# A change to a kernel

A Trainium2 kernel in raw Bass. Each change is traced through the code before it is run; then its result is given, and at the end why.

## The inputs

From the reference program:

~~~python
D_MODEL = 1024
BATCH = 1
SEQ = 1024
DEPTH = 1
DEC_BATCH = 1
DEC_SEQ = 32
PAST_LEN = 512
CHUNK = 64
D_MIX = D_MODEL
D_CONV = D_MIX // 2
CONV_W = 3
N_HEADS = 8
HEAD_DIM = (D_MIX - D_CONV) // N_HEADS
N_KV_HEADS = 2
GROUP = N_HEADS // N_KV_HEADS
IDX_HEADS = 8
IDX_DIM = 64
TOPK_MAX = 256
Q_BLOCK = 128
N_MEM = 256
MEM_HEADS = 4
MEM_HEAD_DIM = D_MODEL // MEM_HEADS
D_FF = 2816
ALPHA = (2.0 * DEPTH) ** 0.25
BETA = (8.0 * DEPTH) ** -0.25
LN_EPS = 1e-5
MIX_SPLITS = (D_CONV, D_CONV, D_CONV, N_HEADS * HEAD_DIM, N_KV_HEADS * HEAD_DIM,
              N_KV_HEADS * HEAD_DIM, IDX_HEADS * IDX_DIM, IDX_DIM, IDX_HEADS)
D_MIX_IN = sum(MIX_SPLITS)
kernel_name = "hybrid_conv_dsa_streaming_step"
_drawn_inputs = setup_inputs
def setup_inputs(seed: int = 0) -> dict:
    key = jax.random.key(seed)
    ks = iter(jax.random.split(key, 40))
    f32 = jnp.float32
    def nrm(shape, scale=1.0):
        return jax.random.normal(next(ks), shape, f32) * scale
    def gain():
        return 1.0 + nrm((DEPTH, D_MODEL), 0.05)
    def bias():
        return nrm((DEPTH, D_MODEL), 0.02)
    return {
        "x_prompt": nrm((BATCH, SEQ, D_MODEL)),
        "x_sample": nrm((DEC_BATCH, DEC_SEQ, D_MODEL)),
        "cache_conv": nrm((DEPTH, DEC_BATCH, CONV_W - 1, D_CONV)),
        "cache_k": nrm((DEPTH, DEC_BATCH, PAST_LEN, N_KV_HEADS, HEAD_DIM)),
        "cache_v": nrm((DEPTH, DEC_BATCH, PAST_LEN, N_KV_HEADS, HEAD_DIM)),
        "cache_idx_k": nrm((DEPTH, DEC_BATCH, PAST_LEN, IDX_DIM)),
        "cache_mem_k": nrm((DEPTH, DEC_BATCH, N_MEM, MEM_HEADS, MEM_HEAD_DIM)),
        "cache_mem_v": nrm((DEPTH, DEC_BATCH, N_MEM, MEM_HEADS, MEM_HEAD_DIM)),
        "mem_prompt": nrm((BATCH, N_MEM, D_MODEL)),
        "ffn1_gate": nrm((DEPTH, D_MODEL, D_FF), D_MODEL ** -0.5),
        "ffn1_up": nrm((DEPTH, D_MODEL, D_FF), D_MODEL ** -0.5),
        "ffn1_down": nrm((DEPTH, D_FF, D_MODEL), BETA * D_FF ** -0.5),
        "ln1_g": gain(), "ln1_b": bias(),
        "w_mix_in": nrm((DEPTH, D_MODEL, D_MIX_IN), D_MODEL ** -0.5),
        "conv_w": nrm((DEPTH, CONV_W, D_CONV), CONV_W ** -0.5),
        "w_mix_out": nrm((DEPTH, D_MIX, D_MODEL), BETA * D_MIX ** -0.5),
        "ln2_g": gain(), "ln2_b": bias(),
        "w_mem_q": nrm((DEPTH, D_MODEL, MEM_HEADS * MEM_HEAD_DIM), D_MODEL ** -0.5),
        "w_mem_k": nrm((DEPTH, D_MODEL, MEM_HEADS * MEM_HEAD_DIM), D_MODEL ** -0.5),
        "w_mem_v": nrm((DEPTH, D_MODEL, MEM_HEADS * MEM_HEAD_DIM), D_MODEL ** -0.5),
        "w_mem_o": nrm((DEPTH, MEM_HEADS * MEM_HEAD_DIM, D_MODEL), BETA * D_MODEL ** -0.5),
        "ln3_g": gain(), "ln3_b": bias(),
        "ffn2_gate": nrm((DEPTH, D_MODEL, D_FF), D_MODEL ** -0.5),
        "ffn2_up": nrm((DEPTH, D_MODEL, D_FF), D_MODEL ** -0.5),
        "ffn2_down": nrm((DEPTH, D_FF, D_MODEL), BETA * D_FF ** -0.5),
        "ln4_g": gain(), "ln4_b": bias(),
    }
def setup_inputs(seed=0):
    import zlib
    import numpy as np
    out = dict(_drawn_inputs(seed))
    spreads = {}
    factors = {'ln2_b': 2.865, 'ln3_b': 2.827, 'ln4_b': 2.93}
    for name, (base, spread) in spreads.items():
        noise = np.random.default_rng([zlib.crc32(name.encode()), seed]).standard_normal(out[name].shape)
        drawn = base * np.exp(spread * noise) if base else spread * noise
        out[name] = __import__('jax').numpy.asarray(drawn.astype(out[name].dtype))
    for name, factor in factors.items():
        out[name] = (out[name] * factor).astype(out[name].dtype)
    return out
~~~

## The kernel

This version passes the check below. Parts that the changes do not touch are left out, as marked.

~~~python
from contextlib import ExitStack
import concourse.bass as bass
from concourse import mybir
F32 = mybir.dt.float32
F32R = mybir.dt.float32r
ALU = mybir.AluOpType
ACT = mybir.ActivationFunctionType
AX_X = mybir.AxisListType.X
P = 128
D = 1024
KD = D // P
F = 2816
SEQ = 1024
DEC = 32
PAST = 512
HALF = SEQ // 2
SKEYS = PAST + DEC
# ... lines 18 to 20 left out
N_MEM = 256
DCONV = 512
KC = DCONV // P
GC = HALF + DEC
# ... lines 25 to 36 left out
FFN_PARTS = [(0, 6), (6, 8), (14, 8)]
RING = 4
class Group:
    def __init__(self, index):
        self.index = index
        self.sample = index == 1
        self.cols = HALF + (DEC if self.sample else 0)
        self.tiles = [(128 * t, 128) for t in range(4)] + ([(HALF, DEC)] if self.sample else [])
        self.halves = [(0, 256), (256, self.cols - 256)]
# ... lines 46 to 48 left out
GROUPS = [Group(0), Group(1)]
# ... lines 50 to 92 left out
        self.p, self.tile, self.name, self.j, self.g, self.half = p, tile, name, j, g, half
        self.nk, self.rows = nk, rows
        self.slot = p % 2
        self.turn = p // 2
        self.col, self.w = (0, g.cols if g else N_MEM) if half is None else g.halves[half]
# ... lines 98 to 103 left out
        self.mid, self.end = [], []
        self.event = 0
        self.tell()
    def tell(self, which=0, after_norm=None, norm=None, kind="", f=0, part=0):
        self.which, self.after_norm, self.norm = which, after_norm, norm
        self.kind, self.f, self.part = kind, f, part
class Plan:
    def __init__(self):
        self.weights = []
        self.products = []
        self.segments = []
        self.events = 0
        self.hidden_done = {}
    def add(self, tile, name, j, g, half, nk, rows=P):
# ... lines 118 to 131 stand in the diff
                    pr.tell(**facts, **more)
                    made.append(pr)
            k += size
            whole += not halves
            if between and not halves and whole % 2 == 0:
                j = between.pop(0)
                self.weights.append((f"w_mem_{'kv'[j // KD]}", P * (j % KD), P, 0, KD))
                made.append(self.add(len(self.weights) - 1, "memkv", j, None, None, KD))
        return made
    def ffn(self, which, g, after_norm, norm, between=()):
        made = []
        for part, (f0, nf) in enumerate(FFN_PARTS):
# ... lines 144 to 151 stand in the diff
                    pr.event = self.events
                    self.hidden_done[which, g.index, part, pr.f, pr.half] = self.events
                    for half in (0, 1) if pr.half is None else ():
# ... lines 155 to 164 stand in the diff
    def square(self, name, weight, g, **facts):
        tiles = [((weight, P * j, P, 0), j, {}) for j in range(KD)]
        return self.stage(name, g, tiles, KD, lambda k: True, **facts)
def norm_strands(made, following, norm, alpha):
    last = [pr for pr in made if pr.half == 1][-4:]
# ... lines 170 to 192 left out
    for half in (0, 1):
        two = [pr for pr in made if pr.half == half][:2]
        for pr in two:
            pr.pair = True
def make_plan():
    plan = Plan()
    g0, g1 = GROUPS
    segments = plan.segments
    segments.append(("load", g0, []))
    def front(g, norm):
        ffn = plan.ffn(1, g, None, norm, list(range(2 * KD)) if g.index == 0 else [])
        tiles = [(("w_mix_in", c0, m, 0), j, dict(kind=kind, f=i)) for j, (kind, i, c0, m) in enumerate(MIX_TILES)]
        mix = plan.stage("mix", g, tiles, KD, lambda k: k < RING, after_norm=norm)
# ... lines 206 to 228 left out
        mix[14].end.append(("spill queries",))
        mix[15].mid.append(("sample keys",) if g.sample else ("next tokens",))
        places = [where for pr in mix[15:] for where in (pr.mid, pr.end)]
        jobs = idx_jobs(g)
        for a in range(len(jobs)):
# ... lines 234 to 246 stand in the diff
        memo = plan.square("memo", "w_mem_o", g, norm=norm + 1)
        memory_strands(memq, memo)
        ffn = plan.ffn(2, g, norm + 1, None)
        pair_up([pr for pr in ffn[:2 * RING]])
# ... lines 251 to 264 stand in the diff
    segments.append(("chain", g1, front(g1, 1)))
    segments.append(("att", g0, []))
    segments.append(("chain", g0, back(g0, 2)))
    segments.append(("att", g1, []))
    segments.append(("chain", g1, back(g1, 4)))
    seen = set()
    for pr in plan.products:
        pr.first = pr.tile not in seen
        seen.add(pr.tile)
    for pr in reversed(plan.products):
        pr.last = pr.tile in seen
# ... lines 276 to 278 left out
PLAN = make_plan()
NT = len(PLAN.weights)
MEMORY_UNITS = [(0, 0), (1, 0), (0, 1), (1, 1)]
# ... lines 282 to 288 left out
MEM_AT = len(load_tiles(GROUPS[0]))
LOAD_AT = {0: 0, 1: MEM_AT + N_MEM // P}
ATT_AT = {0: 0, 1: len(att_jobs(GROUPS[0]))}
IDX_AT = {0: 0, 1: len(idx_jobs(GROUPS[0]))}
# ... lines 293 to 298 stand in the diff
    return g.halves[h]
def encoder_step(nc, ins, outs):
    ctx = ExitStack()
    with ctx:
# ... lines 303 to 314 left out
        XH = place("XH", [P, KD, GC], F32R, r_xh)
        XL = place("XL", [P, KD, GC], F32R, r_xl)
        HH = place("HH", [P, KD, GC], F32R, r_hh)
        HL = place("HL", [P, KD, GC], F32R, r_hl)
        Y = place("Y", [P, KD, GC], F32, r_y)
# ... lines 320 to 330 left out
        KPA = place("KPA", [P, SEQ], F32, r_kpa)
        MH = place("MH", [P, KD, N_MEM], F32R, r_kpa)
        ML = place("ML", [P, KD, N_MEM], F32R, r_kpa + KD * N_MEM * 4)
        KPB = place("KPB", [P, SEQ], F32, region(SEQ * 4))
        KSA = place("KSA", [P, SKEYS], F32, region(SKEYS * 4))
        KSB = place("KSB", [P, SKEYS], F32, region(SKEYS * 4))
# ... lines 337 to 339 left out
        MKT = place("MKT", [P, KD, N_MEM], F32, region(KD * N_MEM * 4))
        MV = place("MV", [P, 2, D], F32, region(2 * D * 4))
        r_kip = region(SEQ * 4)
        KIP = place("KIP", [P, SEQ], F32, r_kip)
        CK = place("CK", [P, 4, 192], F32, r_kip)
        KIS = place("KIS", [P, SKEYS], F32, region(SKEYS * 4))
# ... lines 346 to 349 left out
        MVT = place("MVT", [P, KD, N_MEM], F32, r_sc)
# ... lines 351 to 354 left out
        YOUT = place("YOUT", [P, 2, D], F32, r_sc + 8192)
# ... lines 356 to 359 left out
        KVT = place("KVT", [P, 3, GC], F32, r_a)
# ... lines 361 to 366 left out
        XOUT = place("XOUT", [P, 2, D], F32, r_a)
        CSUM = place("CSUM", [P, GC], F32, r_b)
        QSUM = place("QSUM", [P, GC], F32, r_b + GC * 4)
        SQ = place("SQ", [P, 2, GC], F32, r_b + 2 * GC * 4)
# ... lines 371 to 375 left out
        GB = place("GB", [P, 2, D], F32, r_b)
# ... lines 377 to 381 left out
        MKTOK = place("MKTOK", [P, 2, D], F32, r_a + 8192)
        CMK = place("CMK", [P, 2, D], F32, r_a + 8192)
        ident = place("ident", [P, P], F32, region(512))
        MEAN1 = place("MEAN1", [P, P], F32, region(512))
        MEAN8 = place("MEAN8", [P, P], F32, region(512))
        PART1 = place("PART1", [P, P], F32R, region(512))
        LESS1 = place("LESS1", [P, P], F32R, region(512))
# ... lines 389 to 402 left out
        RSTD = place("RSTD", [P, 2], F32, region(32))
# ... lines 404 to 413 left out
        LIN = ctx.enter_context(nc.psum_tensor("LIN", [P, 2, 1024], F32))
        TR = ctx.enter_context(nc.psum_tensor("TR", [P, 2, 1024], F32))
# ... lines 416 to 420 left out
        def sem(name):
            return ctx.enter_context(nc.semaphore(name))
# ... lines 423 to 428 left out
        product_read = sems("product_read")
        pe_end, act_end, dve_end, pool_end = sem("pe_end"), sem("act_end"), sem("dve_end"), sem("pool_end")
        consts, masks = sem("consts"), sem("masks")
        moved, spilled = sem("moved"), sem("spilled")
        y_spilled, rest_spilled = sem("y_spilled"), sem("rest_spilled")
        queries_loaded = sems("queries_loaded", 4)
        xt_loaded = sems("xt_loaded", 4)
        xt_stored = sems("xt_stored")
        yt_loaded = sems("yt_loaded")
# ... lines 438 to 443 stand in the diff
        shift_done = sems("shift_done")
        first_centred = sems("first_centred")
# ... lines 446 to 460 left out
        var_ready, rstd_ready, xt_ready = sem("var_ready"), sem("rstd_ready"), sem("xt_ready")
# ... lines 462 to 527 left out
        def _(sp):
            for n, (name, c0, width, row, nk) in enumerate(PLAN.weights):
                if n >= 2:
                    sp.wait_ge(lo_split, n - 1)
                sp.dma_start(WRAW[:, n % 2, 0:nk, 0:width], weight[name][:, row:row + nk, c0:c0 + width])\
                    .then_inc(raw_loaded[n % 2], 16)
        @block.tensor
        def _(pe):
            def begin(s):
                if barriers(s):
                    pe.wait_ge(act_end, barriers(s))
                    pe.wait_ge(dve_end, barriers(s))
                    pe.wait_ge(pool_end, barriers(s))
            def linear(prs):
                for pr in prs:
                    if pr.first:
                        pe.wait_ge(lo_split, pr.tile + 1)
                    if pr.turn:
                        pe.wait_ge(product_read[pr.slot], pr.turn)
                lead = prs[0]
                hi, lo = (HH, HL) if lead.name in ("mixout", "memo") or lead.kind == "down" else (XH, XL)
                if lead.name == "memkv":
# ... lines 550 to 558 stand in the diff
                        middle(prs[1])
                    if lead.kind == "down" and lead.j == 0:
                        pe.wait_ge(hidden_lo, PLAN.hidden_done[lead.which, lead.g.index, lead.part, c, lead.half])
                    if lead.after_norm is not None and lead.pair:
                        low_wait(pe, lead.half, lead.after_norm, c)
# ... lines 564 to 590 left out
            def norm_step(norm, h, step):
                g = norm_group(norm)
                c0, w = half_norm(g, h)
# ... lines 594 to 671 left out
            def tokens(g, t):
# ... lines 673 to 680 left out
                pe.transpose(bank(k)[0:rows, 2 * P:2 * P + KIW], KVT[0:KIW, 0, col:col + rows],
                             ident[0:KIW, 0:KIW]).then_inc(tok_done, 1)
            def early(t):
                rows = GROUPS[0].tiles[t][1]
                pe.wait_ge(yt_loaded[t % 2], 16 * (t // 2 + 1))
                if t >= 2:
                    pe.wait_ge(fwd_read, t - 1)
# ... lines 688 to 702 stand in the diff
                k = IDX_AT[g.index] + a
                kmat = KISC if rows == DEC else KIC
                if a == 0:
                    pe.wait_ge(tok_read, TOK_AT[g.index] + len(g.tiles))
                pe.wait_ge(keys_lo, 1 if not g.sample else 3 if rows == DEC else 2)
# ... lines 708 to 715 left out
            def memory_turn(k):
# ... lines 717 to 721 left out
                src = MKT if k < 2 else MVT
# ... lines 723 to 776 left out
            def tokens_before(b):
                return min(b, MEM_AT) + max(0, b - LOAD_AT[1])
            current = [None]
            for s, (name, g, products) in enumerate(PLAN.segments):
                begin(s)
                current[0] = g
# ... lines 783 to 788 stand in the diff
                        to_feature(LOAD_AT[g.index] + t, P)
                elif name == "chain":
                    for prs in paired(products):
# ... lines 792 to 795 left out
                elif name == "att":
                    s0, o0 = ATT_AT[g.index], ATT_AT[g.index] // 4
                    jobs = att_jobs(g)
                    def scores(p):
# ... lines 800 to 804 left out
                        for k0 in range(0, keys, 512):
                            w = min(512, keys - k0)
                            for odd in range(2):
                                h, lo = 4 * kvg + hh + odd, 64 * odd
# ... lines 809 to 815 left out
                    def turn(a):
# ... lines 817 to 854 left out
        def _(act):
# ... lines 856 to 861 left out
            def move(dst, src):
                act.dma_start(dst, src).then_inc(moved, 16)
                moves[0] += 16
            def all_moved():
                act.wait_ge(moved, moves[0])
            def split_hi(n, after=None):
                if n >= NT:
                    return
                name, c0, width, row, nk = PLAN.weights[n]
                act.wait_ge(raw_loaded[n % 2], (n // 2) * 16 + 16)
                if after is not None:
                    act.wait_ge(product, after.p + 1)
                act.activation(WH[:, n % RING, 0:nk, 0:width], WRAW[:, n % 2, 0:nk, 0:width], ACT.Copy).then_inc(hi_split, 1)
            def evac(pr, dst, func=ACT.Copy, scale=1.0):
                act.wait_ge(product, pr.p + 1)
                return act.activation(dst, in_psum(pr), func, scale=scale)
            def from_feature(b, col, rows, hi):
# ... lines 879 to 884 stand in the diff
                act.activation(Y[:, :, col:col + rows], src, ACT.Copy, scale=ALPHA).then_inc(residual, 1)
            def load_tile(g, t):
                src, row, rows, _ = load_tiles(g)[t]
                b = LOAD_AT[g.index] + t
                act.dma_start(XT[XT_OF[b]][0:rows, :], ins[src][0, row:row + rows, :]).then_inc(xt_loaded[b % 4], 16)
# ... lines 890 to 900 stand in the diff
                    act.wait_ge(product_read[pr.slot], pr.turn + 1)
                else:
# ... lines 903 to 905 left out
                act.activation(SQ[:, j % 2, cols(pr)], Y[:, j, cols(pr)], ACT.Square).then_inc(squared[h], 1)
# ... lines 907 to 915 left out
            def norm_step(norm, h, step):
                g = norm_group(norm)
                c0, w = half_norm(g, h)
# ... lines 919 to 976 left out
            def tokens(g, t):
# ... lines 978 to 993 left out
                act.dma_start(outs[f"ik_{sfx}"][0, 0, r0:r0 + rows],
                              TOK[0:rows, k % 2, 2 * P:2 * P + 64]).then_inc(tok_stored[k % 2], 16)
            def load_y(t):
                if t >= 2:
# ... lines 998 to 1003 stand in the diff
                act.dma_start(spill_y[g.index][:, :, c0:c0 + w], Y[:, :, c0:c0 + w]).then_inc(y_spilled, 16)
            def spill_queries(g):
                for pr in [pr for pr in PLAN.products if pr.name == "mix" and pr.g is g and pr.kind == "q"]:
                    act.wait_ge(product_read[pr.slot], pr.turn + 1)
                act.dma_start(spill_q[g.index][:, :, 0:g.cols], QX[:, 0:KC, 0:g.cols]).then_inc(rest_spilled, 16)
            def spill_conv(g, i):
                act.wait_ge(yc_hi, KC * g.index + i + 1)
                act.wait_ge(yc_lo, KC * g.index + i + 1)
                act.dma_start(spill_ch[g.index][:, i, 0:g.cols], YCH[:, i, 0:g.cols].bitcast(F32)).then_inc(rest_spilled, 16)
                act.dma_start(spill_cl[g.index][:, i, 0:g.cols], YCL[:, i, 0:g.cols].bitcast(F32)).then_inc(rest_spilled, 16)
            def index_query(g, h):
# ... lines 1015 to 1019 left out
                lo, c0 = 64 * (h % 2), g.tiles[score_tiles(g)[0][0]][0]
# ... lines 1021 to 1032 left out
            def memory_turn(k):
                act.wait_ge(pt_done, k + 1)
                act.activation((MKTOK if k < 2 else MV)[:, k % 2, :], TR[:, k % 2, :], ACT.Copy).then_inc(pt_read, 1)
                if k % 2:
                    act.wait_ge(pt_read, k + 1)
                    buf, out = ((MKTOK, outs["mem_k"]), (MV, outs["mem_v"]))[k // 2]
# ... lines 1039 to 1058 left out
            def take_up(strand):
# ... lines 1060 to 1064 left out
                elif kind == "load":
                    t = what[0]
                    _, _, rows, col = load_tiles(current[0])[t]
# ... lines 1068 to 1072 left out
                elif kind == "index keys":
                    all_moved()
                    keys = HALF * (current[0].index + 1)
                    act.activation(KIC[:, 0, 0:keys], KIP[:, 0:keys], ACT.Copy).then_inc(keys_hi, 1)
                elif kind == "sample keys":
                    act.wait_ge(query_lo, 2 * HEADS)
                    act.activation(KISC[:, 0, :], KIS[:, :], ACT.Copy).then_inc(keys_hi, 1)
                elif kind == "index query":
# ... lines 1081 to 1086 stand in the diff
                    spill_queries(current[0])
                elif kind == "spill conv":
                    spill_conv(current[0], *what)
                elif kind == "tails":
                    act.wait_ge(yc_lo, 2 * KC)
# ... lines 1092 to 1107 left out
                elif kind == "gains":
                    for r, nm in enumerate(("g", "b")):
                        act.dma_start(GB[:, r, :], ins[f"ln4_{nm}"][0:1, :].to_broadcast([P, D])).then_inc(gb_loaded, 16)
                    load_y(0)
                    load_y(1)
# ... lines 1113 to 1125 stand in the diff
                base = ADDED_AT[pr.which, pr.g.index]
                if pr.kind == "gate":
                    if pr.part:
                        act.wait_ge(added, base + KD * pr.part)
                    evac(pr, FG[:, 0, cols(pr)], ACT.Silu).then_inc(product_read[pr.slot], 1)
# ... lines 1131 to 1137 left out
                elif pr.half is None:
# ... lines 1139 to 1141 left out
                    evac(pr, FG[:, pr.j % 2, cols(pr)]).then_inc(product_read[pr.slot], 1)
                elif pr.norm is not None:
                    statistics(pr)
            def consume_mix(pr):
                g, kind, i, n = pr.g, pr.kind, pr.f, pr.rows
# ... lines 1147 to 1168 stand in the diff
                    evac(pr, QX[:, i, cols(pr)]).then_inc(product_read[pr.slot], 1)
                elif kind == "h":
                    q = KC * g.index + i
                    if q >= 1:
                        act.wait_ge(yc_lo, q)
                    evac(pr, HB[:, 0:g.cols]).then_inc(product_read[pr.slot], 1)
# ... lines 1175 to 1197 left out
            def consume(pr):
# ... lines 1199 to 1204 left out
                elif pr.name in ("mixout", "memo"):
                    statistics(pr)
                else:
                    consume_memkv(pr)
            current = [None]
# ... lines 1210 to 1231 stand in the diff
                        act.dma_start(MVS[:, :, :], ins["cache_mem_v"][0, 0].rearrange("(b p) h d -> p b (h d)", p=P))\
                            .then_inc(mem_loaded, 16)
                    for prs in paired(products):
                        for pr in prs:
                            for strand in pr.mid:
                                take_up(strand)
                        for pr in prs:
                            consume(pr)
# ... lines 1240 to 1246 stand in the diff
                                take_up(strand)
                    if name == "chain" and products[-1].which == 2 and g.sample:
                        act.wait_ge(tails_stored, 2 * KC * 16)
                        for k in range(2):
                            act.wait_ge(yout_stored[k], 16 * ((EARLY + 1 - k) // 2))
# ... lines 1252 to 1258 left out
                elif name == "att":
# ... lines 1260 to 1268 left out
                    def out_hi(q):
                        t, col, rows, keys, kvg, _ = jobs[4 * q]
# ... lines 1271 to 1276 left out
                    for a in range(len(jobs)):
# ... lines 1278 to 1282 left out
                        slot = (0, 2, 1, 3)[hh]
                        for i, (k0, n) in enumerate(turn_pieces(g)[a]):
# ... lines 1285 to 1287 left out
                            blocks = slice(k0 // P, (k0 + n + P - 1) // P)
                            src = turn_bank(c).rearrange("p (k q) -> p k q", q=P)[0:depth, 0:(n + P - 1) // P, 0:rows]
# ... lines 1290 to 1295 left out
        def _(dve):
# ... lines 1297 to 1308 left out
            def low(b, col, rows, hi, lo):
                dve.wait_ge(back_hi, b + 1)
# ... lines 1311 to 1316 stand in the diff
                    name, c0, width, row, nk = PLAN.weights[k]
                    dve.wait_ge(hi_split, k + 1)
                    dve.tensor_tensor(WL[:, k % RING, 0:nk, 0:width], WRAW[:, k % 2, 0:nk, 0:width],
                                      WH[:, k % RING, 0:nk, 0:width].bitcast(F32), ALU.subtract).then_inc(lo_split, 1)
                    lows[0] += 1
            lows = [0]
            def index_query(g, h):
                lo, c0 = 64 * (h % 2), g.tiles[score_tiles(g)[0][0]][0]
# ... lines 1325 to 1358 left out
            def last_norm(k, t, rows, buf, stored):
                q = t % 2
                src = TR[0:rows, q, :]
                dve.wait_ge(fwd_done, k + 1)
                for h in range(2):
                    last = dve.bn_stats(ST[0:rows, q, 6 * h:6 * h + 6], src[:, 512 * h:512 * h + 512])
                link(last)
                link(dve.bn_aggr(MVAR[0:rows, q, :], ST[0:rows, q, :]))
                dve.tensor_scalar(VE[0:rows, q:q + 1], MVAR[0:rows, q, 1:2], EPS, None, ALU.add).then_inc(var_ready, 1)
                if t >= 2:
# ... lines 1369 to 1374 stand in the diff
                                         ALU.mult, ALU.add).then_inc(xt_ready, 1)
            def add_square(pr, j):
# ... lines 1377 to 1381 left out
                before = SQ[:, 0, cols(pr)] if j == 1 else running
# ... lines 1383 to 1404 left out
            def norm_step(norm, h, step):
                g = norm_group(norm)
                c0, w = half_norm(g, h)
# ... lines 1408 to 1490 left out
            def take_up(strand):
# ... lines 1492 to 1496 left out
                elif kind == "load":
                    t = what[0]
                    _, _, rows, col = load_tiles(current[0])[t]
# ... lines 1500 to 1520 left out
                elif kind == "select":
                    select(GROUPS[what[0]])
                elif kind == "early":
                    t = what[0]
                    if t == 0:
# ... lines 1526 to 1533 stand in the diff
                q = KC * g.index + i
                if kind == "c":
                    before = PLAN.products[pr.p - 1]
# ... lines 1537 to 1566 left out
            def consume(pr):
# ... lines 1568 to 1571 left out
                elif pr.kind == "down" and pr.half is not None:
                    y = Y[:, pr.j, cols(pr)]
                    if pr.j == 0:
                        dve.wait_ge(added, ADDED_AT[pr.which, pr.g.index] + 2 * KD)
                    dve.wait_ge(product, pr.p + 1)
                    dve.tensor_tensor(y, in_psum(pr), y, ALU.add).then_inc(product_read[pr.slot], 1)
            current = [None]
            for s, (name, g, products) in enumerate(PLAN.segments):
# ... lines 1580 to 1590 stand in the diff
                        for pr in prs:
                            for strand in pr.mid:
                                take_up(strand)
# ... lines 1594 to 1598 left out
                elif name == "att":
# ... lines 1600 to 1615 left out
                    def out_lo(q):
                        t, col, rows, keys, kvg, _ = jobs[4 * q]
# ... lines 1618 to 1640 left out
        def _(pool):
# ... lines 1642 to 1666 left out
            def move(dst, src):
                pool.dma_start(dst, src).then_inc(spilled, 16)
                moves[0] += 16
            def all_moved():
                pool.wait_ge(spilled, moves[0])
            def root(k, t, rows):
                pool.wait_ge(var_ready, k + 1)
                pool.tensor_tensor(RSTD[0:rows, t % 2:t % 2 + 1], VE[0:rows, t % 2:t % 2 + 1], MHALF[0:rows, :], ALU.pow)\
                    .then_inc(rstd_ready, 1)
            def norm_step(norm, h, step):
                g = norm_group(norm)
                c0, w = half_norm(g, h)
# ... lines 1679 to 1683 left out
                if 3 <= step <= 10 and step - 3 in POOL_LOW:
                    j = step - 3
                    pool.wait_ge(x_hi[h], KD * norm + j + 1)
                    pool.tensor_tensor(XL[:, j, c0:c0 + w], Y[:, j, c0:c0 + w], XH[:, j, c0:c0 + w].bitcast(F32),
                                       ALU.subtract).then_inc(x_lo[h], 1)
            def take_up(strand):
                kind, *what = strand
                if kind == "norm":
                    norm_step(*what)
# ... lines 1693 to 1699 stand in the diff
                    return
                pool.wait_ge(product_read[pr.slot], pr.turn + 1)
                if j == 1:
# ... lines 1703 to 1705 left out
                before = Y[:, 0, cols(pr)] if j == 1 else CSUM[:, cols(pr)]
# ... lines 1707 to 1724 left out
            current = [None]
# ... lines 1726 to 1772 left out
def kernel(**inputs):
# ... lines 1774 to 1777 left out
    arrays, ins, outs = {}, {}, {}
    for name in _INS:
        a = _np.ascontiguousarray(inputs[name])
        arrays[f"in_{name}"] = a
        ins[name] = nc.dram_tensor(f"in_{name}", a.shape, mybir.dt.from_np(a.dtype), kind="ExternalInput").ap()
    for name, shape in _OUTS:
        outs[name] = nc.dram_tensor(f"out_{name}", shape, F32, kind="ExternalOutput").ap()
# ... lines 1785 to 1787 left out
~~~

## The check

Each version is built for the chip and then run in the instruction-level simulator with its race detector on. The run must end, and the outputs must be finite and agree with the reference within bounds. A version can fail by a data race, a semaphore race, a deadlock, NaN or inf, wrong values, a read of memory that it has not written, or a refusal by the build. The simulator fills memory that was never written with NaN and refuses most reads of bytes that still belong to an earlier tile.

## Change 1, to the kernel above

~~~diff
--- before.py
+++ after.py
@@ -118,14 +118,14 @@
         pr = Product(len(self.products), tile, name, j, g, half, nk, rows)
         self.products.append(pr)
         return pr
-    def stage(self, name, g, tiles, nk, blocks, between=(), **facts):
+    def stage(self, name, g, tiles, nk, blocks, between=(), order=(0, 1), **facts):
         made, k, whole = [], 0, 0
         while k < len(tiles):
             halves = blocks(k)
             size = min(RING, len(tiles) - k) if halves else 1
             base = len(self.weights)
             self.weights += [(*src, nk) for src, _, _ in tiles[k:k + size]]
-            for half in (0, 1) if halves else (None,):
+            for half in order if halves else (None,):
                 for i in range(size):
                     src, j, more = tiles[k + i]
                     pr = self.add(base + i, name, j, g, half, nk, src[2])
@@ -144,8 +144,11 @@
             tiles = [((f"ffn{which}_{kind}", P * f, P, 0), f, dict(kind=kind, f=f - f0, part=part))
                      for f in range(f0, f0 + nf) for kind in ("gate", "up")]
             split = part == 0
-            ups = self.stage("ffn", g, tiles, KD, lambda k: split and k < RING, between, which=which,
-                             after_norm=after_norm if split else None)
+            final = part == len(FFN_PARTS) - 1
+            halves = final and (norm is not None or g.sample)
+            order = (1, 0) if norm is None else (0, 1)
+            ups = self.stage("ffn", g, tiles, KD, lambda k: split and k < RING or halves and k == 2 * nf - 2, between,
+                             order if halves else (0, 1), which=which, after_norm=after_norm if split else None)
             for pr in ups:
                 if pr.kind == "up":
                     self.events += 1
@@ -155,10 +158,8 @@
                         self.hidden_done[which, g.index, part, pr.f, half] = self.events
                     if pr.half is not None:
                         self.hidden_done[which, g.index, part, pr.f, None] = self.events
-            final = part == len(FFN_PARTS) - 1
-            halves = final and (norm is not None or g.sample)
             tiles = [((f"ffn{which}_down", P * d, P, f0), d, dict(kind="down", part=part)) for d in range(KD)]
-            downs = self.stage("ffn", g, tiles, nf, lambda k: halves, between, which=which,
+            downs = self.stage("ffn", g, tiles, nf, lambda k: halves, between, order, which=which,
                                norm=norm if final else None)
             made += ups + downs
         return made
@@ -234,13 +235,16 @@
             places[a * 23 // len(jobs) if g.sample else a].append(("index job", a))
         for i in range(KC - 1):
             mix[18 + 3 * i].mid.append(("spill conv", i))
-        mix[-1].end.append(("spill conv", KC - 1))
+        if g.sample:
+            mix[-1].end.append(("spill conv", KC - 1))
+        mix[6].end.append(("key rows", "index", 0))
+        mix[7].end.append(("key rows", "index", 64))
+        mix[8].end.append(("key rows", "keys", 0))
+        mix[10].end.append(("key rows", "keys", 64))
         mix[-1].end.append(("close",))
         return ffn + mix
     def back(g, norm):
         mixout = plan.square("mixout", "w_mix_out", g, norm=norm)
-        if g.index == 0:
-            mixout[4].end.append(("tails",))
         memq = plan.square("memq", "w_mem_q", g, after_norm=norm)
         pair_up(memq)
         norm_strands(mixout, memq, norm, False)
@@ -251,14 +255,15 @@
         norm_strands(memo, ffn, norm + 1, True)
         if g.index == 0:
             ffn[2 * RING].mid.append(("select", 1))
+            ffn[20].end.append(("tails",))
         else:
             ffn[2 * RING].mid.append(("gains",))
             for t in range(4):
                 ffn[12 + 12 * t].end.append(("early", t))
-            last = [pr for pr in ffn if pr.half == 1][-4:]
-            last[0].end.append(("final", 0))
-            last[1].end.append(("final", 1))
-            last[3].end.extend([("final", t) for t in (2, 3, 4)])
+            last = [pr for pr in ffn if pr.half == 0][-4:]
+            for k in range(3):
+                last[k].end.append(("final", k))
+            last[3].end.extend([("final", 3), ("final", 4)])
         return mixout + memq + memo + ffn
     segments.append(("chain", g0, front(g0, 0)))
     segments.append(("load", g1, []))
@@ -293,6 +298,7 @@
 TOK_AT = {0: 0, 1: len(GROUPS[0].tiles)}
 ADDED_AT = {(1, 0): 0, (1, 1): 2 * KD, (2, 0): 4 * KD, (2, 1): 7 * KD}
 EARLY = len(GROUPS[0].tiles)
+FINAL = [2, 3, 4, 0, 1]
 XT_OF = [0, 1, 2, 3, 0, 1, 2, 3, 4, 2, 3]
 SPILLS = 1 + 2 * KC
 def half_norm(g, h):
@@ -438,6 +444,8 @@
         yout_stored = sems("yout_stored")
         tails_stored = sem("tails_stored")
         back_done, back_hi, back_lo = sem("back_done"), sem("back_hi"), sem("back_lo")
+        first_hi, first_lo = sem("first_hi"), sem("first_lo")
+        late_ready = sem("late_ready")
         residual = sem("residual")
         fwd_done, fwd_read = sem("fwd_done"), sem("fwd_read")
         shift_source = sems("shift_source")
@@ -550,9 +558,15 @@
                     hi, lo = MH, ML
                     if lead.j == 0:
                         pe.wait_ge(back_lo, LOAD_AT[1])
-                if lead.which == 1 and lead.part == 0 and lead.half is not None and lead.j + (lead.kind == "up") == 0:
-                    pe.wait_ge(back_lo, LOAD_AT[lead.g.index] + (len(lead.g.tiles) if lead.half else 2))
+                opens = lead.which == 1 and lead.part == 0 and lead.half is not None and lead.j + (lead.kind == "up") == 0
+                if opens and lead.half == 1:
+                    pe.wait_ge(back_lo, LOAD_AT[lead.g.index] + len(lead.g.tiles))
                 for c in range(lead.nk):
+                    if opens and lead.half == 0 and c % 4 == 0:
+                        if c:
+                            pe.wait_ge(back_lo, LOAD_AT[lead.g.index] + 2)
+                        else:
+                            pe.wait_ge(first_lo, 2 * lead.g.index + 2)
                     if c == 4:
                         middle(lead)
                     if c == 6 and len(prs) == 2:
@@ -688,15 +702,16 @@
                 for d in range(KD):
                     last = pe.transpose(TR[0:rows, t % 2, d * P:(d + 1) * P], YT[:, t % 2, d, 0:rows], ident[:, :])
                 last.then_inc(fwd_done, 1)
-            def final(t):
+            def final(k):
                 g = GROUPS[1]
+                t = FINAL[k]
                 col, rows = g.tiles[t]
                 h = int(t not in g.half_tiles[0])
-                pe.wait_ge(fwd_read, EARLY + max(t - 1, 0))
+                pe.wait_ge(fwd_read, EARLY + max(k - 1, 0))
                 pr = [pr for pr in PLAN.products if pr.g is g and pr.kind == "down" and pr.half == h][-1]
                 pe.wait_ge(product_read[pr.slot], pr.turn + 1)
                 for d in range(KD):
-                    last = pe.transpose(TR[0:rows, t % 2, d * P:(d + 1) * P], Y[:, d, col:col + rows], ident[:, :])
+                    last = pe.transpose(TR[0:rows, k % 2, d * P:(d + 1) * P], Y[:, d, col:col + rows], ident[:, :])
                 last.then_inc(fwd_done, 1)
             def index_job(g, a):
                 t, rows, k0, w, h = idx_jobs(g)[a]
@@ -783,6 +798,8 @@
                 if s == 0:
                     pe.wait_ge(consts, 3)
                     pe.wait_ge(masks, 6)
+                    for _ in range(16):
+                        pe.matmul(LIN[:, 0, 0:P], PART1[:, :], LESS1[:, :], start=True, stop=True)
                 if name == "load":
                     pe.wait_ge(relu_done, IDX_AT[g.index])
                     for t in range(2):
@@ -879,6 +896,11 @@
                 act.wait_ge(back_done, b + 1)
                 src = TR[:, b % 2, :].rearrange("p (d t) -> p d t", d=KD)[:, :, 0:rows]
                 act.activation(hi[:, :, col:col + rows], src, ACT.Copy).then_inc(back_hi, 1)
+            def from_feature_part(b, col, part):
+                if part == 0:
+                    act.wait_ge(back_done, b + 1)
+                src = TR[:, b % 2, 512 * part:512 * part + 512].rearrange("p (d t) -> p d t", d=4)
+                act.activation(XH[:, 4 * part:4 * part + 4, col:col + P], src, ACT.Copy).then_inc((first_hi, back_hi)[part], 1)
             def residual_of(b, col, rows):
                 act.wait_ge(back_lo, b + 1)
                 src = TR[:, b % 2, :].rearrange("p (d t) -> p d t", d=KD)[:, :, 0:rows]
@@ -890,11 +912,11 @@
             def load_memory(t):
                 b = MEM_AT + t
                 act.dma_start(XT[XT_OF[b]][:, :], ins["mem_prompt"][0, t * P:(t + 1) * P, :]).then_inc(xt_loaded[b % 4], 16)
-            def store_out(g, t, buf, stored):
+            def store_out(g, t, k, buf, stored):
                 col, rows = g.tiles[t]
                 row = g.index * HALF + col
                 dst = outs["y_sample"][0] if rows == DEC else outs["y_prompt"][0, row:row + rows, :]
-                act.dma_start(dst, buf[0:rows, t % 2, :]).then_inc(stored[t % 2], 16)
+                act.dma_start(dst, buf[0:rows, k % 2, :]).then_inc(stored[k % 2], 16)
             def square(pr, j):
                 h = pr.half
                 if j:
@@ -998,6 +1020,23 @@
                     act.wait_ge(fwd_done, t - 1)
                 col, rows = GROUPS[0].tiles[t]
                 act.dma_start(YT[:, t % 2, :, 0:rows], spill_y[0][:, :, col:col + rows]).then_inc(yt_loaded[t % 2], 16)
+            def key_rows(g, kind, b):
+                c0 = g.index * HALF
+                j = 0 if kind == "index" else 1
+                pr = [pr for pr in PLAN.products if pr.name == "mix" and pr.g is g and pr.j == j and pr.half == 1][0]
+                act.wait_ge(product_read[pr.slot], pr.turn + 1)
+                if kind == "index":
+                    move(KIP[b:b + 64, c0:c0 + HALF], KVT[0:64, 0, 0:HALF])
+                    if g.sample:
+                        move(KIS[b:b + 64, PAST:SKEYS], KVT[0:64, 0, HALF:])
+                else:
+                    move(KPB[b:b + 64, c0:c0 + HALF], KVT[64 - b:128 - b, 1, 0:HALF])
+                    if g.sample:
+                        move(KSB[b:b + 64, PAST:SKEYS], KVT[64 - b:128 - b, 1, HALF:])
+                    if b == 0:
+                        move(KPA[:, c0:c0 + HALF], KVT[:, 1, 0:HALF])
+                    elif g.sample:
+                        move(KSA[:, PAST:SKEYS], KVT[:, 1, HALF:])
             def spill_residual(g, h):
                 c0, w = g.halves[h]
                 act.wait_ge(x_hi[h], KD * (g.index + 1))
@@ -1081,6 +1120,8 @@
                     index_query(current[0], *what)
                 elif kind == "index job":
                     index_job(current[0], *what)
+                elif kind == "key rows":
+                    key_rows(current[0], *what)
                 elif kind == "spill residual":
                     spill_residual(current[0], *what)
                 elif kind == "spill queries":
@@ -1113,13 +1154,16 @@
                 elif kind == "early":
                     t = what[0]
                     act.wait_ge(xt_ready, t + 1)
-                    store_out(GROUPS[0], t, YOUT, yout_stored)
+                    store_out(GROUPS[0], t, t, YOUT, yout_stored)
                     if t + 2 < EARLY:
                         load_y(t + 2)
                 elif kind == "final":
-                    t = what[0]
-                    act.wait_ge(xt_ready, EARLY + t + 1)
-                    store_out(GROUPS[1], t, XOUT, xt_stored)
+                    k = what[0]
+                    if k < len(FINAL) - 1:
+                        act.wait_ge(late_ready, k + 1)
+                    else:
+                        act.wait_ge(xt_ready, EARLY + 1)
+                    store_out(GROUPS[1], FINAL[k], k, XOUT, xt_stored)
             def g_first(pr):
                 return pr.g.sample and pr.part == 0 and pr.f == 0 and pr.half == 0
             def consume_ffn(pr):
@@ -1147,22 +1191,6 @@
                 c0 = g.index * HALF
                 if kind in ("kiw", "k", "v"):
                     evac(pr, KVT[0:n, pr.j, cols(pr)]).then_inc(product_read[pr.slot], 1)
-                    if pr.half == 0:
-                        return
-                    act.wait_ge(product_read[pr.slot], pr.turn + 1)
-                    if kind == "kiw":
-                        for b in (0, 64):
-                            move(KIP[b:b + 64, c0:c0 + HALF], KVT[0:64, 0, 0:HALF])
-                            if g.sample:
-                                move(KIS[b:b + 64, PAST:SKEYS], KVT[0:64, 0, HALF:])
-                    if kind == "k":
-                        move(KPA[:, c0:c0 + HALF], KVT[:, 1, 0:HALF])
-                        for b in (0, 64):
-                            move(KPB[b:b + 64, c0:c0 + HALF], KVT[64 - b:128 - b, 1, 0:HALF])
-                            if g.sample:
-                                move(KSB[b:b + 64, PAST:SKEYS], KVT[64 - b:128 - b, 1, HALF:])
-                        if g.sample:
-                            move(KSA[:, PAST:SKEYS], KVT[:, 1, HALF:])
                 elif kind == "qi":
                     evac(pr, QX[:, 4 + i, cols(pr)]).then_inc(product_read[pr.slot], 1)
                 elif kind == "q":
@@ -1210,22 +1238,29 @@
             for s, (name, g, products) in enumerate(PLAN.segments):
                 begin(s)
                 current[0] = g
-                if name == "load":
-                    if not g.sample:
-                        for t in range(4):
-                            load_tile(g, t)
+                if name == "load" and not g.sample:
+                    load_tile(g, 0)
+                    load_tile(g, 1)
                     for t in range(2):
-                        from_feature(LOAD_AT[g.index] + t, P * t, P, XH)
-                        if g.sample:
-                            load_tile(g, t + 3)
-                        else:
-                            split_hi(t)
+                        for part in range(2):
+                            from_feature_part(t, P * t, part)
+                        load_tile(g, t + 2)
+                        split_hi(t)
                     for t in range(2):
-                        residual_of(LOAD_AT[g.index] + t, P * t, P)
-                        if not g.sample:
-                            load_memory(t)
-                    if not g.sample:
-                        split_hi(2)
+                        residual_of(t, P * t, P)
+                        load_memory(t)
+                    split_hi(2)
+                elif name == "load":
+                    b = LOAD_AT[g.index]
+                    for part in range(2):
+                        for t in range(2):
+                            from_feature_part(b + t, P * t, part)
+                    before = PLAN.segments[s - 1][2][-1]
+                    split_hi(before.tile + RING, before)
+                    for t in range(2):
+                        load_tile(g, t + 3)
+                        residual_of(b + t, P * t, P)
+                    spill_conv(GROUPS[0], KC - 1)
                 elif name == "chain":
                     if name == "chain" and products[0].name == "mixout" and g.sample:
                         act.dma_start(MKTS[:, :, :], mem_keys[:, :, :]).then_inc(mem_loaded, 16)
@@ -1240,7 +1275,8 @@
                         if prs[0].p == 0:
                             split_hi(RING - 1)
                         for pr in prs:
-                            if pr.last:
+                            if pr.last and not (pr is products[-1] and PLAN.segments[s + 1:] and
+                                                PLAN.segments[s + 1][0] == "load"):
                                 split_hi(pr.tile + RING, pr)
                         for pr in prs:
                             for strand in pr.end:
@@ -1311,6 +1347,13 @@
                 src = TR[:, b % 2, :].rearrange("p (d t) -> p d t", d=KD)[:, :, 0:rows]
                 dve.tensor_tensor(lo[:, :, col:col + rows], src, hi[:, :, col:col + rows].bitcast(F32), ALU.subtract)\
                     .then_inc(back_lo, 1)
+            def low_part_of(b, col, part):
+                dve.wait_ge((first_hi, back_hi)[part], first_of(b) if part == 0 else b + 1)
+                src = TR[:, b % 2, 512 * part:512 * part + 512].rearrange("p (d t) -> p d t", d=4)
+                hi, lo = (buf[:, 4 * part:4 * part + 4, col:col + P] for buf in (XH, XL))
+                dve.tensor_tensor(lo, src, hi.bitcast(F32), ALU.subtract).then_inc((first_lo, back_lo)[part], 1)
+            def first_of(b):
+                return b + 1 if b < MEM_AT else b - LOAD_AT[1] + 3
             def first_lows(n):
                 while lows[0] < min(n, NT):
                     k = lows[0]
@@ -1369,6 +1412,8 @@
                     dve.wait_ge(stored[q], 16 * (t // 2))
                 dve.scalar_tensor_tensor(buf[0:rows, q, :], src, MVAR[0:rows, q, 0:1], GB[0:rows, 0, :],
                                          ALU.subtract, ALU.mult).then_inc(fwd_read, 1)
+                if EARLY <= k < EARLY + len(FINAL) - 1:
+                    return
                 dve.wait_ge(fwd_read, k + 1)
                 dve.wait_ge(rstd_ready, k + 1)
                 dve.scalar_tensor_tensor(buf[0:rows, q, :], buf[0:rows, q, :], RSTD[0:rows, q:q + 1], GB[0:rows, 1, :],
@@ -1526,8 +1571,8 @@
                         dve.wait_ge(gb_loaded, 32)
                     last_norm(t, t, GROUPS[0].tiles[t][1], YOUT, yout_stored)
                 elif kind == "final":
-                    t = what[0]
-                    last_norm(EARLY + t, t, GROUPS[1].tiles[t][1], XOUT, xt_stored)
+                    k = what[0]
+                    last_norm(EARLY + k, k, GROUPS[1].tiles[FINAL[k]][1], XOUT, xt_stored)
             def consume_mix(pr):
                 g, kind, i = pr.g, pr.kind, pr.f
                 ps = in_psum(pr)
@@ -1580,11 +1625,15 @@
                 begin(s)
                 current[0] = g
                 if name == "load":
-                    for t in range(2):
-                        low(LOAD_AT[g.index] + t, P * t, P, XH, XL)
-                        if not g.sample:
+                    if g.sample:
+                        for part in range(2):
+                            for t in range(2):
+                                low_part_of(LOAD_AT[1] + t, P * t, part)
+                    else:
+                        for t in range(2):
+                            for part in range(2):
+                                low_part_of(t, P * t, part)
                             first_lows(t + 1)
-                    if not g.sample:
                         first_lows(3)
                 elif name == "chain":
                     for prs in paired(products):
@@ -1693,7 +1742,14 @@
                 elif kind == "early":
                     root(what[0], what[0], GROUPS[0].tiles[what[0]][1])
                 elif kind == "final":
-                    root(EARLY + what[0], what[0], GROUPS[1].tiles[what[0]][1])
+                    k = what[0]
+                    rows = GROUPS[1].tiles[FINAL[k]][1]
+                    root(EARLY + k, k, rows)
+                    if k < len(FINAL) - 1:
+                        pool.wait_ge(fwd_read, EARLY + k + 1)
+                        pool.wait_ge(rstd_ready, EARLY + k + 1)
+                        pool.scalar_tensor_tensor(XOUT[0:rows, k % 2, :], XOUT[0:rows, k % 2, :], RSTD[0:rows, k % 2:k % 2 + 1],
+                                                  GB[0:rows, 1, :], ALU.mult, ALU.add).then_inc(late_ready, 1)
             def statistics(pr):
                 h, j = pr.half, pr.j
                 if not 1 <= j < KD - 1:
~~~

### Trace

**Step 1. The hunks in order.**
- `stage`: new `order` for the half loop.
- `ffn`: the last gate/up pair of a halved final part (`k == 2 * nf - 2`) is run in halves; order is (1, 0) when `norm is None`.
- `front`: key moves become strands at mix[6], [7], [8], [10]; for group 0 the last conv spill leaves mix[-1].
- `back`: `tails` moves to ffn[20].end; the finals hang on the last four half-0 downs.
- `FINAL = [2, 3, 4, 0, 1]`; new semaphores `first_hi`, `first_lo`, `late_ready`.
- PE: split opening wait; `final(k)` uses TR bank k % 2; 16 warm-up matmuls into LIN.
- ACT: `from_feature_part`, `store_out` with k, `key_rows`, new final waits, reordered load segment, one withheld `split_hi`.
- DVE: `low_part_of`, `first_of`; `last_norm` returns early for k = EARLY..EARLY+3.
- Pool: the second half of the final norm on XOUT, incrementing `late_ready`.

**Step 2. Plan indices.** The final part has nf = 8, so k = 14 takes min(4, 2) = 2 tiles: gate and up of f = 21, each in both halves. Group 1's second FFN runs half 1 first. `hidden_done` gets its half key and the None key, so the down wait finds a value for every c. For group 0's first FFN, whole tiles give 4 memkv insertions in part 0's ups, 4 in its downs, and 8 in part 1's ups; that already uses the 16. The lost whole pair in part 2 costs nothing.

**Step 3. Do the load parts count correctly?** Group 0 ACT order is t0p0, t0p1, t1p0, t1p1. `first_hi` reaches 1, 2, and DVE waits for 1, 2. With MEM_AT = 4 and LOAD_AT[1] = 6, group 1 gives `first_of(6)` = 3 and `first_of(7)` = 4, while `back_hi` waits are 7 and 8. PE opens on `first_lo` 2 or 4, then at c = 4 on `back_lo` LOAD_AT + 2. Parts 0 and 1 cover XH and XL columns d 0..3 and 4..7, exactly what c < 4 and c >= 4 read. Counts agree.

**Step 4. XT reuse.** Group 1's loads b = 9, 10 go to XT slots 2, 3, last held by b = 6, 7. Both `back_done` waits come in the part-0 loop before `load_tile(g, t + 3)`. Group 0's b = 4, 5 go to slots 0, 1 after `back_done` 1 and 2. Closed by `act.wait_ge(back_done, b + 1)`.

**Step 5. Could the withheld split hang?** ACT issues `split_hi(before.tile + RING, before)` after its four part copies, which need only PE's transposes. If Pool stands on that `hi_split`, ACT does not need Pool before issuing it, unless `barriers(s)` for this load segment demands `pool_end`. The body of `barriers` and Pool's chain tail are left out, so no fault can be claimed.

**Step 6. Key rows.** The first mix block is j 0..3 half 0 at mix[0..3], half 1 at mix[4..7]. KVT j = 0 and j = 1 are complete after mix[4] and mix[5], before the first strands at mix[6].end. `act.wait_ge(product_read[pr.slot], pr.turn + 1)` precedes each DMA. For b = 0 and 64, KPB receives KVT[64:128] and KVT[0:64], as in the removed lines; KPA goes at b = 0, KSA at b = 64 when sample. The placement of "index keys" is left out.

**Step 7. Warm-up.** PART1 and LESS1 are F32R [128, 128]; the waits `consts` 3 and `masks` 6 stand before. LIN is then overwritten by PE itself, and matmuls complete in program order. Output is 128 columns of one bank. Their writers are left out.

**Step 8. Final order on PE.** The three half-1 tiles 2, 3, 4 are transposed first, after half 1's last down is read; tiles 0 and 1 wait on half 0's last down. k = 0 waits `fwd_read` EARLY, k = 2 waits EARLY + 1, so bank 0 is free of k = 0's DVE read. k = 4 waits EARLY + 3. TR is ordered.

**Step 9. XOUT.** DVE writes XOUT[q], increments `fwd_read`; Pool waits `fwd_read` EARLY + k + 1 and `rstd_ready`, then rewrites it; ACT waits `late_ready` k + 1 and stores. DVE at k = 2 waits `stored[0]` at 16, at k = 4 at 32. The last tile raises `xt_ready` to EARLY + 1, which ACT awaits. GB is covered transitively through DVE's `gb_loaded` wait and `var_ready`. XOUT holds.

**Step 10. The removed waits on DVE.** The early return skips `dve.wait_ge(fwd_read, k + 1)` and `dve.wait_ge(rstd_ready, k + 1)`. The second also told DVE that Pool's `root` had finished reading VE. What now protects VE[:, q] between k and k + 2?
- k = 0: DVE writes VE[:, 0:1], incrementing `var_ready` to EARLY + 1. Pool waits for it and reads VE[:, 0:1] in the `ALU.pow`.
- k = 1: DVE writes VE[:, 1:2]. No stored wait, as t = 1.
- k = 2: DVE waits `fwd_done` EARLY + 3, runs bn_stats and bn_aggr, then writes VE[0:32, 0:1]. The wait on `stored[0]`, which would imply Pool's work on k = 0, comes after this write (`if t >= 2:` follows the tensor_scalar).

**Step 11. Does another path reach DVE from Pool?** `fwd_done` EARLY + 3 comes from PE, which waits `fwd_read` EARLY + 1 (DVE) and `product_read` (DVE for halved downs). Half-0 downs j = 4..7 are not `first`, since half 1 opened those tiles, so there is no `lo_split` wait; j is not 0, so neither `hidden_lo` nor `added` applies. ACT has no evacuation for these downs with norm None. Pool's only outputs are `rstd_ready`, which DVE does not await until k = 4, and `late_ready`, which only ACT awaits. ACT's store feeds `stored`, awaited too late. No printed edge orders root(EARLY + 0)'s read before the k = 2 write.

**Step 12. Later slots.** At k = 3 the VE[:, 1:2] write follows k = 2's `stored[0]` wait, which covers root(0) only, not root(1). At k = 4, k = 3's `stored[1]` covers Pool's k = 1, not root(2). The same hole repeats. RSTD is safe: for k < 4 Pool alone reads and writes it, with its own `rstd_ready` wait between one access of a column and the next, and DVE's k = 4 read awaits `rstd_ready`.

**Step 13. Weighing.** Engines run independently with only semaphores between them, as the Trainium skill's architecture overview says, so DVE may rewrite VE[0:32, 0] while Pool still has its read of k = 0 pending. The conflict is structural: no ordering edge exists on any schedule, though values would usually be right by timing. The hang question of step 5 rests on unseen lines. The forecast is a data race on VE between Pool's `root` and DVE's `last_norm` two finals later.

Verdict before the run: it fails with a data race (chance of passing: 14 in 100).

### Result

The version was refused by the build.

~~~text
ValueError: I-27360: Engine Pool is invalid for TensorScalarPtr instruction. Must be DVE. A scalar_tensor_tensor runs only on the Vector engine (DVE), and the compiler refuses the program. Use nc.vector.scalar_tensor_tensor
  line 1841, in kernel: encoder_step(nc, ins, outs)
  line 1689, in encoder_step: @block.gpsimd
  line 1816, in _: take_up(strand)
  line 1751, in take_up: pool.scalar_tensor_tensor(XOUT[0:rows, k % 2, :], XOUT[0:rows, k % 2, :], RSTD[0:rows, k % 2:k % 2 + 1],
~~~

## Trying a fix

The message refuses `pool.scalar_tensor_tensor(XOUT[0:rows, k % 2, :], ...)`: that form runs only on DVE. The change set this off by moving the second affine pass of the first four finals to Pool. No other printed Pool line uses the form. Pool already runs `tensor_tensor`, so a multiply by broadcast RSTD and an add of GB supply the same value there and keep the move. The add reads what the multiply wrote, so it needs a wait: `late_ready` then rises by two per tile, and ACT must wait for 2 * k + 2. The refusal also hides the missing edge of steps 10 to 12. `rstd_ready` at k - 1 before DVE rewrites VE proves that `root` of two tiles earlier has finished.

~~~diff
--- before.py
+++ after.py
@@ -1161,5 +1161,5 @@
                     k = what[0]
                     if k < len(FINAL) - 1:
-                        act.wait_ge(late_ready, k + 1)
+                        act.wait_ge(late_ready, 2 * k + 2)
                     else:
                         act.wait_ge(xt_ready, EARLY + 1)
@@ -1408,4 +1408,6 @@
                 link(last)
                 link(dve.bn_aggr(MVAR[0:rows, q, :], ST[0:rows, q, :]))
+                if t >= 2:
+                    dve.wait_ge(rstd_ready, k - 1)
                 dve.tensor_scalar(VE[0:rows, q:q + 1], MVAR[0:rows, q, 1:2], EPS, None, ALU.add).then_inc(var_ready, 1)
                 if t >= 2:
@@ -1749,6 +1751,9 @@
                         pool.wait_ge(fwd_read, EARLY + k + 1)
                         pool.wait_ge(rstd_ready, EARLY + k + 1)
-                        pool.scalar_tensor_tensor(XOUT[0:rows, k % 2, :], XOUT[0:rows, k % 2, :], RSTD[0:rows, k % 2:k % 2 + 1],
-                                                  GB[0:rows, 1, :], ALU.mult, ALU.add).then_inc(late_ready, 1)
+                        pool.tensor_tensor(XOUT[0:rows, k % 2, :], XOUT[0:rows, k % 2, :],
+                                           RSTD[0:rows, k % 2:k % 2 + 1].to_broadcast([rows, D]), ALU.mult).then_inc(late_ready, 1)
+                        pool.wait_ge(late_ready, 2 * k + 1)
+                        pool.tensor_tensor(XOUT[0:rows, k % 2, :], XOUT[0:rows, k % 2, :], GB[0:rows, 1, :],
+                                           ALU.add).then_inc(late_ready, 1)
             def statistics(pr):
                 h, j = pr.half, pr.j
~~~

Both replacements use an operation that Pool already runs, and the counts 2k + 1 and 2k + 2 order multiply, add and store. The new DVE wait needs only an earlier `root`, whose `var_ready` DVE has already raised, so it closes the VE race without a cycle. Risks are `to_broadcast` on an SBUF slice and faults elsewhere in the large change, such as the withheld `split_hi` or the moved key strands, that the refusal hid. A pass is more likely than not. Chance of passing: 70 in 100.

The patched version passed the check.

The run confirms that the build accepts the two Pool `tensor_tensor` calls with the broadcast RSTD, and that outputs and ordering pass; the patched version was not run on a chip. It cures the refusal and keeps this work on Pool, giving up only the single combined operation. The `rstd_ready` wait was not tested alone. At `t >= 2` it also stands in the early tiles, where the preceding tile's wait already covers it.

## Why change 1 failed

What decides the case is a rule of the builder, known here from its message: a `scalar_tensor_tensor` may be issued only on DVE. It depends on no value, address or schedule, and it acts while `encoder_step` is being built. Before the change this pass ran on DVE inside `last_norm`, which is why the form was accepted.

The same code carried `dve.wait_ge(rstd_ready, k + 1)` for every tile. Besides guarding the read of RSTD, that wait kept DVE from rewriting VE before `root` had read it.

On a chip. The build refuses this version, so no program exists and nothing reaches a chip.

The trace in hindsight. Step 9 went wrong. It followed the semaphores around Pool's rewrite of XOUT and ended with "XOUT holds", without testing whether Pool may run `pool.scalar_tensor_tensor` at all. In the printed code every other Pool compute call is a `pool.tensor_tensor`, while `scalar_tensor_tensor` otherwise appears only as `dve.`. That contrast is a warning, not proof; it made the new call a question of engine and form to settle first.

Steps 10 to 12 found, as far as the printed lines show, a missing order on VE. The patched version closes it: at k = EARLY + 2 its new wait asks `rstd_ready` for EARLY + 1, which is `root` of two tiles earlier. Whether the race detector would have reported the gap is not known, since no run built the program without that wait. Step 13 ranked the race first, although a build refusal comes before any race.

To carry over. When a change moves an operation to another engine, check first that this engine may issue that instruction form: `scalar_tensor_tensor` is refused on Pool and must be on DVE. Then check the waits that the old engine's code carried, such as the one on `rstd_ready`.
